# Gated-linear-attention and HGRN mixing with a convolutional gated feed-forward network

A Trainium2 kernel in raw Bass, and a series of changes to it. Each change is traced through the code, then its result is given.

The mixer runs four groups of 18 projection units; SP loads weights into `raw`, ScalarE rounds them into `w_hi`, VectorE subtracts to get `w_lo`, and PE forms each product from three matmuls into PSUM. Each group then handles three heads over four tiles of 128 tokens, each tile cut into two chunks of 64. ScalarE makes the decay factors in `exps`, VectorE multiplies keys in `times_k`, Pool multiplies queries in `times_q`, and PE runs `turn`, `score`, the state matmuls and `outputs`. Most head buffers have two sets picked by `h % 2`. Engines run separate programs, ordered only by counted semaphores through `wait_ge` and `then_inc`.

## The inputs

The reference program's inputs, by name, type and shape:

~~~text
x: float32 [1, 512, 1024]
c: float32 [1, 1024]
w_ada: float32 [1, 1024, 6144]
b_ada: float32 [1, 6144]
norm_mix_w: float32 [1, 1024]
w_in: float32 [1, 1024, 9232]
w_gk2: float32 [1, 16, 512]
b_gk2: float32 [1, 512]
gla_norm_w: float32 [1, 256]
hgrn_lb: float32 [2, 1024]
hgrn_norm_w: float32 [1, 128]
w_out: float32 [1, 1024, 1024]
norm_ffn_w: float32 [1, 1024]
w_up: float32 [1, 1024, 5632]
conv_w: float32 [1, 3, 5632]
conv_b: float32 [1, 5632]
w_down: float32 [1, 2816, 1024]
final_norm_w: float32 [1024]
~~~

## The kernel

This version passes the check below. Parts that the changes do not touch are left out, as marked.

~~~python
from contextlib import ExitStack
import concourse.bass as bass
from concourse import mybir
F32 = mybir.dt.float32
F32R = mybir.dt.float32r
BF16 = mybir.dt.bfloat16
U32 = mybir.dt.uint32
ALU = mybir.AluOpType
ACT = mybir.ActivationFunctionType
P = 128
D = 1024
T = 512
KT = D // P
TT = T // P
CHUNK = 64
NCH = T // CHUNK
GROUPS = 4
D_FF = 2816
FT = D_FF // P
GLA_QK, GLA_V, LOWRANK = 512, 1024, 16
GLA_DV = GLA_V // GROUPS
HGRN_DV = 128
LOGIT_NORM = 16.0
SCALE2 = 1.0 / 128
EPS = 1e-6
GQ, GK, GV, GG = 0, GLA_QK, 2 * GLA_QK, 2 * GLA_QK + GLA_V
GLR = GG + GLA_V
HQ = GLR + LOWRANK
HF, HI, HG, MA, MB = (HQ + i * D for i in range(1, 6))
VALUES = [(GV, 256), (GV + P, 256), (HI, 256), (HI + P, 256)]
REST = [(HF, 256), (HF + P, 256), (GG, 256), (GG + P, 256), (MA, 256), (MA + P, 256),
        (HQ, 256), (HQ + P, 256), (HG, 256), (HG + P, 256), (MB, 256), (MB + P, 256)]
UNITS_FIRST = VALUES + [(GQ, P), (GK, P)] + REST
UNITS = [(GQ, P), (GK, P)] + VALUES + REST
NU = len(UNITS)
U_MIX = 0
U_OUT = U_MIX + GROUPS * NU
U_UP = U_OUT + KT
U_DOWN = U_UP + 2 * FT
U_END = U_DOWN + FT
RING, RAW = 6, 3
AHEAD = 4
LAST = 18
S_A, S_HQ, S_B = 8, 12, 14
N_ACT, N_DVE = 16, 10
B_PROJ, B_MISC, B_STATE, B_O = 0, 2, 4, 6
V_BANKS = (0, 1, 4, 5)
OUT_BANKS = (0, 1, 4, 5)
TAKE_AFTER = (0, 1, 3, 5)
MISC_Z = 2
MISC_T = (2, 2, 3)
MISC_S = (3, 3, 2)
O_B = (6, 7, 2, 3)
GROUP_STATES = 3 * (TT - 1)
EARLY = 3 * P
M_LO = (7, 7, 8, 8, 8, 8, 9, 10)
V_BADA, V_NMIX, V_NFFN, V_CONVB, V_LB, V_BGK = 0, 48, 56, 64, 108, 124
V_TAP0, V_TAP1, V_TAP2 = 128, 172, 256
PIECES = KT // 2
SUMS_AFTER = {(0, 0): 1, (1, 2): 2, (3, 2): 3}
TURN_AFTER = {(0, 1): 1, (1, 3): 2, (3, 3): 3}
def slot(u):
    return u % RING
def raw_slot(u):
    return (u - AHEAD) % RAW
def raw_count(u):
    return (u - AHEAD) // RAW + 1
def act_count(n):
    return n + 1 if n < S_HQ else n - 1
def dve_count(n):
    return n - S_A + 1
def freed(n, first):
    m = n - RING
    if first and m < 4:
        return 4
    if m < 0:
        return 0
    for quad in (2, S_A, S_B):
        if quad <= m < quad + 4 and not (first and quad == 2):
            return quad + 4
    return m + 1
ADA_LOADS = {5: (0,), 6: (1,), 8: (2,), 9: (3,), 11: (4, 5), 15: (6,), 16: (7,)}
ADA_LOADS_FIRST = {8: (0,), 9: (1,), 10: (2,), 12: (3,), 14: (4,), 16: (5,), 17: (6,), 18: (7,)}
ADA_ROWS = (1, 2, 4, 5, 7, 8, 11, 15)
ADA_ROWS_FIRST = (5, 6, 7, 8, 11, 12, 13, 15)
HI_AT = {0: (2, 3, 4), 1: (5,), 3: (6,), 4: (7,), 6: (8, 9, 10), 7: (11,), 8: (12,), 9: (13,),
         12: (14, 15, 16), 13: (17,), 14: (18,), 15: (19,)}
HI_AT_FIRST = {1: (5,), 4: (6,), 5: (7, 8), 6: (9, 10), 7: (11,), 8: (12,), 9: (13,),
               12: (14, 15, 16), 13: (17,), 14: (18,), 15: (19,)}
def build(nc, x, c, w_ada, b_ada, norm_mix_w, w_in, w_gk2, b_gk2, gla_norm_w, hgrn_lb, hgrn_norm_w,
          w_out, norm_ffn_w, w_up, conv_w, conv_b, w_down, final_norm_w, out):
    ctx = ExitStack()
    with ctx:
        def sem(name):
            return ctx.enter_context(nc.semaphore(name))
        def sbuf(stack):
            def alloc(name, shape, dt=F32):
                return stack.enter_context(nc.sbuf_tensor(name, shape, dt))
            return alloc
# ... lines 100 to 182 left out
        gf_dram = nc.dram_tensor("gf_dram", [D], F32, kind="Internal").ap()
        xT_dram = nc.dram_tensor("xT_saved_dram", [P, KT, T], F32, kind="Internal").ap()
        ps = ctx.enter_context(nc.psum_tensor("ps", [P, 8, T], F32))
# ... lines 186 to 297 left out
        def unit_view(w):
            return w[0].rearrange("(k p) c -> p k c", p=P)
        win_v, wout_v, wup_v, wada_v = map(unit_view, (w_in, w_out, w_up, w_ada))
        wdown_v = w_down[0].rearrange("(f p) n -> f p n", p=P)
        def prod_wait(eng, g, n):
            m, gg = (n - 2, g) if n >= 2 else (n - 2 + NU, g - 1)
            if m < S_A:
                eng.wait_ge(taken_act, gg * N_ACT + act_count(m))
            else:
                eng.wait_ge(taken_dve, gg * N_DVE + dve_count(m))
        def u_of(w, t):
            if w == 0:
                return ps[:, B_STATE + t // 2, (t % 2) * 2 * P:(t % 2 + 1) * 2 * P]
            return ps[:, B_STATE + w - 1, t * P:(t + 1) * P]
        def by_chunk(ap, odd):
            return ap.rearrange("p (t c i) -> p t c i", c=2, i=CHUNK)[:, :, odd]
        def one_per_chunk(h, odd):
            return decay[:, h].rearrange("p (t c) -> p t c", c=2)[:, :, odd:odd + 1].to_broadcast([P, TT, CHUNK])
        block = ctx.enter_context(nc.Block())
        @block.sync
        def _(sp):
            sp.dma_start(c_row[:], c[0].rearrange("(r p) -> r p", p=P)).then_inc(c_in, 16)
            for t in range(TT):
                sp.dma_start(x_tok[:, t], x[0, t * P:(t + 1) * P, :]).then_inc(x_in[t], 16)
            for i in range(PIECES):
                if i >= 2:
                    sp.wait_ge(ada0_summed, i - 1)
# ... lines 325 to 332 left out
            def load(u, src, free):
                if free is not None:
                    sp.wait_ge(lo_made, free)
                sp.dma_start(raw[:, raw_slot(u)], src).then_inc(raw_in[raw_slot(u)], 16)
            def ada_loads(g, ms):
                for m in ms:
                    if isinstance(g, int) and m == 0:
                        sp.wait_ge(proj_done, 1)
                    elif not (isinstance(g, int) and m < 2):
                        sp.wait_ge(ada_used, g * 8 + m - 1)
                    sp.dma_start(ada_w[:, m % 2], wada_v[:, m, bass.ds(g * D + 2 * D, D)]
                                 ).then_inc(ada_in[m % 2], 16)
            def group_loads(g, first):
                for n in range(NU):
# ... lines 347 to 349 left out
                    if first and n == S_A:
                        sp.dma_start(gnw_b[:], gla_norm_w.to_broadcast([P, 2 * P])).then_inc(nw_in, 16)
                        sp.dma_start(hnw_b[:], hgrn_norm_w.to_broadcast([P, P])).then_inc(nw_in, 16)
                    if not (first and n < AHEAD):
                        load(u, win_v[:, :, bass.ds(g * step + c0, P)],
# ... lines 355 to 402 left out
        def _(pool):
# ... lines 404 to 412 left out
            pool.wait_ge(gk2_zero, 1)
            for j in range(4):
                pool.dma_start(gk2[32 * j:32 * j + LOWRANK, :], w_gk2[0]).then_inc(gk2_in, 16)
            pool.memset(scan_mask[:], 1.0).then_inc(mask_made, 1)
            pool.memset(causal[:], 1.0).then_inc(mask_made, 1)
            pool.wait_ge(mask_made, 2)
            pool.memset(scan_mask[:].rearrange("p (c t) -> p c t", t=CHUNK)[:, :, 0:1], 0.0).then_inc(mask_made, 1)
            pool.affine_select(out=causal[:], in_=causal[:], compare_op=ALU.is_ge, fill=0.0, base=0,
                               pattern=[[1, P]], channel_multiplier=-1).then_inc(mask_made, 1)
            pool.wait_ge(proj_done, 1)
            pool.memset(sT[:], 0.0).then_inc(mask_made, 1)
            def times_q(g, h, q):
                s = h % 2
                pool.wait_ge(exp_made, g * 15 + 5 * h + 4)
                pool.tensor_tensor(qs[:, s], qs[:, s], q, ALU.mult).then_inc(qq_made, 1)
                pool.wait_ge(exp_made, g * 15 + 5 * h + 5)
                pool.tensor_tensor(qx[:, s], by_chunk(qe[:, s], 1), by_chunk(q, 1), ALU.mult).then_inc(qd_made, 1)
                pool.tensor_tensor(by_chunk(qe[:, s], 1), by_chunk(qe[:, s], 1), one_per_chunk(h, 0), ALU.mult
                                   ).then_inc(qd_made, 1)
                pool.wait_ge(qd_made, g * 6 + 2 * h + 2)
                pool.tensor_tensor(qe[:, s], qe[:, s], q, ALU.mult).then_inc(qq_made, 1)
            def gate_mul(g, j):
                n = S_A + j if j < TT else S_B + j - TT
                pool.wait_ge(taken_act, g * N_ACT + act_count(n))
                pool.tensor_tensor(sg[:, j % 2, 0:2 * P], sg[:, j % 2, 0:2 * P], sg[:, j % 2, 2 * P:T], ALU.mult
                                   ).then_inc(sides_made, 1)
                pool.wait_ge(taken_dve, g * N_DVE + dve_count(n))
                pool.wait_ge(sides_made, g * 2 * TT + j + 1)
                pool.tensor_tensor(gate[:, j], gate[:, j], sg[:, j % 2, 0:2 * P], ALU.mult).then_inc(gated, 1)
            def both(g, t):
                pool.wait_ge(y_made, g * 3 * TT + TT + 2 * t + 2)
                pool.tensor_tensor(gate[:, t], gate[:, t], gate[:, TT + t], ALU.add).then_inc(summed, 1)
# ... lines 445 to 472 left out
        def _(act):
            def split_hi(u, count, free):
                act.wait_ge(raw_in[raw_slot(u)], count)
                if free is not None:
                    act.wait_ge(proj_done, free)
                act.activation(w_hi[:, slot(u)].rearrange("p k c -> p (k c)"),
                               raw[:, raw_slot(u)].rearrange("p k c -> p (k c)"), ACT.Copy).then_inc(hi_made, 1)
            def split_hi_g(g, n):
                u = U_MIX + n
                first = isinstance(g, int) and g == 0
                split_hi(u, (g * (NU // RAW) + raw_count(u)) * 16,
                         None if first and n < RING else g * NU + freed(n, first))
            act.wait_ge(rows_zero, 1)
            def row(dst, src, n):
                act.dma_start(rows[dst % P:dst % P + n, dst // P, :], src).then_inc(rows_in, 16)
            row(V_BADA, b_ada[0].rearrange("(r p) -> r p", p=P), 48)
            row(V_NMIX, norm_mix_w[0].rearrange("(r p) -> r p", p=P), 8)
# ... lines 490 to 500 left out
            for t in range(TT):
# ... lines 502 to 506 left out
                if t:
                    act.wait_ge(x_turned, 2 * t - 1)
                    act.activation(xT[:, 0:4, (t - 1) * P:t * P], ps[:, 2 + (2 * t - 2) % 4].rearrange("p (k c) -> p k c", c=P),
                                   ACT.Copy).then_inc(xT_made_act, 1)
            act.wait_ge(start_dve, 3)
            act.activation(rst[:, :], rst[:, :], ACT.Sqrt).then_inc(start_act, 1)
            act.wait_ge(x_turned, 2 * TT - 1)
            act.activation(xT[:, 0:4, (TT - 1) * P:], ps[:, 4].rearrange("p (k c) -> p k c", c=P),
                           ACT.Copy).then_inc(xT_made_act, 1)
            act.wait_ge(rb_done, 1)
            act.activation(rb[:], ps[:, 6], ACT.Copy).then_inc(rb_made, 1)
            def ada0_take(i):
                act.wait_ge(ada0_summed, i + 1)
                act.wait_ge(ada0_turned, i)
                act.activation(ada_row[:], ps[:, 7, 0:P], ACT.Copy).then_inc(ada0_row_made, 1)
            def first_hi(i):
                act.wait_ge(w_first_in[i], 32)
                act.activation(w_hi[:, 0:4, 2 * i:2 * i + 2].rearrange("p u k c -> p k u c"),
                               w_first[:, 2 * i:2 * i + 2], ACT.Copy).then_inc(hi_made, 1)
            ada0_take(0)
            first_hi(0)
# ... lines 528 to 537 left out
            act.activation(lbt[:, 1:3].rearrange("p a k -> p (a k)"), lbt[:, 1:3].rearrange("p a k -> p (a k)"),
                           ACT.Exp).then_inc(start_act, 1)
            act.wait_ge(lr_done, 1)
            act.activation(lrT[:, :], ps[:, B_MISC], ACT.Copy).then_inc(lr_taken, 1)
            def exps(g, h, inv):
                s = h % 2
                act.wait_ge(d_made, g * 6 + 2 * h + 2)
                if h == 2:
                    act.wait_ge(o_done, g * 3 + 1)
                else:
                    act.wait_ge(o_done, g * 3)
                act.activation(kp[:, s], d_last[:, s], ACT.Exp, scale=-inv).then_inc(exp_made, 1)
                act.activation(decay[:, h], bcum[:, s, CHUNK - 1::CHUNK], ACT.Exp, scale=inv).then_inc(exp_made, 1)
                act.activation(ks[:, s], d_ref[:, s], ACT.Exp, scale=-inv).then_inc(exp_made, 1)
                act.activation(qs[:, s], d_ref[:, s], ACT.Exp, scale=inv).then_inc(exp_made, 1)
                act.activation(qe[:, s], bcum[:, s], ACT.Exp, scale=inv).then_inc(exp_made, 1)
            def softplus(g):
                act.wait_ge(z_made, g + 1)
                act.activation(lg[:, 1], lg[:, 0], ACT.Abs).then_inc(soft_step, 1)
                act.wait_ge(soft_step, g * 3 + 1)
                act.activation(lg[:, 1], lg[:, 1], ACT.Exp, scale=-1.0).then_inc(soft_step, 1)
                act.wait_ge(soft_step, g * 3 + 2)
                act.activation(lg[:, 1], lg[:, 1], ACT.Ln, bias=one_c).then_inc(soft_step, 1)
            def take_kT(g, h):
                act.wait_ge(turned, g * 3 + h + 1)
                act.wait_ge(u_done, g * 3 + (1 if h == 2 else 0))
                act.activation(kT[:, h % 2].rearrange("p t c -> p (t c)"), ps[:, MISC_T[h]], ACT.Copy
                               ).then_inc(kT_made, 1)
            def gla_rms(g):
                act.wait_ge(o_done, g * 3 + 1)
                for t in range(TT):
                    act.wait_ge(sq_made, g * 12 + max(t - 1, 0))
                    act.activation(squares[:, (t % 2) * 2 * P:(t % 2 + 1) * 2 * P],
                                   ps[:, B_O + t // 2, (t % 2) * 2 * P:(t % 2 + 1) * 2 * P], ACT.Square,
                                   accum_out=rms[:, t:t + 1]).then_inc(sq_made, 1)
                root(g, 0, 0, TT, GLA_DV)
            def hgrn_rms(g):
                for i in range(2 * TT):
                    w, t = i // TT, i % TT
                    if t == 0:
                        act.wait_ge(o_done, g * 3 + 2 + w)
                    act.wait_ge(sq_made, g * 12 + TT + max(i - 3, 0))
                    act.activation(squares[:, (i % 4) * P:(i % 4 + 1) * P], ps[:, O_B[t], w * P:(w + 1) * P],
                                   ACT.Square, accum_out=rms[:, TT + i:TT + i + 1]).then_inc(sq_made, 1)
                root(g, 1, TT, 3 * TT, HGRN_DV)
                act.activation(cols[:, 62:63], one_c, ACT.Sigmoid)
            def root(g, i, a, b, dv):
                act.wait_ge(sq_made, g * 12 + b)
                act.wait_ge(y_made, g * 12)
                act.activation(rn[:, a:b], rms[:, a:b], ACT.Ln, bias=eps_c, scale=SCALE2 / dv).then_inc(rms_made, 1)
                act.wait_ge(rms_made, g * 2 + i + 1)
                act.activation(rn[:, a:b], rn[:, a:b], ACT.Exp, scale=-0.5).then_inc(rn_made, 1)
            def take_merged(g):
                act.wait_ge(xT_out, 16)
                act.wait_ge(mt_done, g * TT + TT)
                for i in range(2):
                    act.activation(merged[:, bass.ds(g * 2 + i, 1), :].rearrange("p a t -> p (a t)"),
                                   ps[:, B_STATE + i], ACT.Copy).then_inc(merged_made, 1)
            def merged_hi_early():
                act.wait_ge(merged_made, 6)
                act.wait_ge(proj_done, U_OUT - 1)
                for k in range(6):
                    act.activation(h_hi[:, k, 0:EARLY], merged[:, k, 0:EARLY], ACT.Copy).then_inc(m_hi_made, 1)
            def merged_hi_late(a, b):
                act.wait_ge(proj_done, U_OUT)
                act.activation(h_hi[:, a:b, EARLY:T], merged[:, a:b, EARLY:T], ACT.Copy).then_inc(m_hi_made, 1)
            def group(g, first, last):
                v0 = 0 if first else 2
                q0 = 4 if first else 0
                for n in range(NU):
# ... lines 608 to 611 left out
                    if n == 8:
                        for i in range(2):
                            act.wait_ge(sig_made, g * 4 + i + 1)
                            act.activation(lg[:, i], lg[:, i], ACT.Ln, bias=lb[:, bass.ds(g * 2 + i, 1)],
                                           scale=omlb[:, bass.ds(g * 2 + i, 1)]).then_inc(ln_made, 1)
                        take_kT(g, 0)
                    if n == 10:
                        exps(g, 1, 1.0)
                    if n == 11:
                        exps(g, 2, 1.0)
                    for m in (HI_AT_FIRST if first else HI_AT).get(n, ()):
                        split_hi_g(g, m)
                    if n == 3 and not first:
                        take_merged(g - 1)
                    if n == 12:
                        take_kT(g, 1)
                        take_kT(g, 2)
                    if n == 14:
                        gla_rms(g)
                    if n == 16:
                        hgrn_rms(g)
                    if last and n == 17:
                        merged_hi_early()
                    act.wait_ge(proj_done, g * NU + U_MIX + n + 1)
                    bank = ps[:, V_BANKS[n] if first and n < 4 else B_PROJ + (U_MIX + n) % 2]
                    if v0 <= n < v0 + 4:
                        act.activation(v[:, n - v0], bank, ACT.Copy).then_inc(taken_act, 1)
                    elif n == q0:
                        act.wait_ge(qq_made, g * 6)
                        act.activation(qry[:, 1], bank, ACT.Copy).then_inc(taken_act, 1)
                    elif n == q0 + 1:
                        act.wait_ge(kk_made, g * 6)
                        act.activation(key[:, 1], bank, ACT.Copy).then_inc(taken_act, 1)
                    elif n in (6, 7):
                        i = n - 6
# ... lines 647 to 649 left out
                        else:
                            act.wait_ge(kk_made, g * 6 + 2)
                        act.activation(lg[:, i], bank, ACT.Sigmoid).then_inc(sig_made, 1)
                        act.activation(key[:, i], bank, ACT.Sigmoid, scale=-1.0).then_inc(taken_act, 1)
                    elif S_HQ <= n < S_B:
                        act.wait_ge(qq_made, g * 6 + 2)
                        act.activation(qry[:, n - S_HQ], bank, ACT.Sigmoid).then_inc(sig_made, 1)
                    else:
# ... lines 658 to 668 left out
            def split_u(u):
                split_hi(u, 16 * raw_count(u), u - 5)
# ... lines 671 to 673 left out
            for k in (6, 7):
                act.activation(h_hi[:, k], ps[:, B_STATE + k - 6], ACT.Copy).then_inc(m_hi_made, 1)
            split_hi(U_OUT + 4, 16 * raw_count(U_OUT + 4), U_OUT)
            split_hi(U_OUT + 5, 16 * raw_count(U_OUT + 5), U_OUT)
            act.activation(cols[:, 62:63], one_c, ACT.Ln).then_inc(start_act, 1)
            for j in range(KT):
# ... lines 680 to 683 left out
                act.wait_ge(a_ffn_made, 1)
                act.activation(prod[:, KT + j], hres[:, j], ACT.Copy, scale=a_ffn[:, j:j + 1]).then_inc(ha_made, 1)
                if 1 <= j < KT - 1:
                    split_u(U_OUT + j + 5)
            act.wait_ge(ss2_done, 1)
            act.activation(rn2[:], ps[:, B_MISC], ACT.Ln, bias=eps_c, scale=1.0 / D).then_inc(rn2_step, 1)
            act.wait_ge(rn2_step, 1)
            act.activation(rn2[:], rn2[:], ACT.Exp, scale=-0.5).then_inc(rn2_step, 1)
            for k in range(KT):
                act.wait_ge(n_made, k + 1)
# ... lines 694 to 697 left out
            def conv_unit(r, m):
                u = U_UP + m
                if not (isinstance(r, int) and m < 2):
                    split_hi(u + AHEAD, (r * 2 + raw_count(u + AHEAD)) * 16, r * 6 + u + AHEAD - 5)
                ch = r * 3 + (m // 2) + (m % 2) * FT
                act.wait_ge(proj_done, r * 6 + u + 1)
                act.activation(conv[:, m], ps[:, m], ACT.Identity, bias=vecs[:, bass.ds(ch + V_CONVB, 1)],
                               scale=vecs[:, bass.ds(ch + V_TAP2, 1)]).then_inc(conv_a, 1)
            def silu_unit(r, m):
                act.wait_ge(conv_made, r * 6 + m + 1)
                act.activation(conv[:, m], conv[:, m], ACT.Silu).then_inc(gate_made, 1)
# ... lines 709 to 712 left out
            with act.Fori(1, 7) as r:
                for m in range(6):
                    act.wait_ge(prod_made, r * 3 + m // 2 - 2)
                    conv_unit(r, m)
                    if m % 2:
                        silu_unit(r, m - 1)
            def prod_hi(r, f, free, dst=None):
                act.wait_ge(prod_made, r * 6 + f + 1)
                act.wait_ge(proj_done, free)
                act.activation(dst if dst is not None else h_hi[:, f % 6], prod[:, bass.ds(r * 6 + f, 1), :].rearrange("p a t -> p (a t)"),
                               ACT.Copy).then_inc(p_hi_made, 1)
            act.wait_ge(prod_made, 19)
            for m in range(2):
# ... lines 726 to 731 left out
                act.activation(conv[:, m], ps[:, m], ACT.Identity, bias=vecs[:, V_CONVB + ch:V_CONVB + ch + 1],
                               scale=vecs[:, V_TAP2 + ch:V_TAP2 + ch + 1]).then_inc(conv_a, 1)
            act.wait_ge(conv_made, 43)
            act.activation(conv[:, 0], conv[:, 0], ACT.Silu).then_inc(gate_made, 1)
# ... lines 736 to 743 left out
            for t in range(TT):
# ... lines 745 to 748 left out
                act.wait_ge(frs_made, 2 * t + 2)
                act.activation(frs[:, t:t + 1], frs[:, t:t + 1], ACT.Sqrt, scale=float(D)).then_inc(fsq_made, 1)
                act.wait_ge(fsq_made, 3 * t + 3)
                if t < TT - 1:
# ... lines 753 to 761 left out
        def _(dve):
            def split_lo(u, count):
                dve.wait_ge(hi_made, count)
                dve.tensor_tensor(w_lo[:, slot(u)].rearrange("p k c -> p (k c)"),
                                  raw[:, raw_slot(u)].rearrange("p k c -> p (k c)"),
                                  w_hi[:, slot(u)].rearrange("p k c -> p (k c)").bitcast(F32),
                                  ALU.subtract).then_inc(lo_made, 1)
# ... lines 769 to 774 left out
            dve.wait_ge(start_dve, 1)
            dve.tensor_copy(c_rep[:], c_act.unsqueeze(2).to_broadcast([P, KT, 32])).then_inc(c_rep_made, 1)
            def ada0_finish(i):
                k0 = 2 * i
                def part(ap):
                    return ap.rearrange("p (a b) -> p a b", b=KT)[:, :, k0:k0 + 2]
                dve.wait_ge(ada0_turned, i + 1)
# ... lines 782 to 789 left out
            def x_scaled(k):
                if k >= 2:
                    dve.wait_ge(h_full_made, k - 1)
                    dve.wait_ge(h_lo_made, k - 1)
                dve.scalar_tensor_tensor(out=xs[:, k % 2], in0=xT[:, k], scalar=a_mix[:, k:k + 1], in1=rb[:],
                                         op0=ALU.mult, op1=ALU.mult).then_inc(xs_made, 1)
            def h_rest(k):
                dve.wait_ge(h_hi_made, k + 1)
                dve.scalar_tensor_tensor(out=h_lo[:, k], in0=xs[:, k % 2], scalar=ada[:, k:k + 1],
                                         in1=h_hi[:, k].bitcast(F32), op0=ALU.add, op1=ALU.subtract
                                         ).then_inc(h_lo_made, 1)
            def first_lo(i):
                dve.wait_ge(hi_made, i + 1)
                part = w_hi[:, 0:4, 2 * i:2 * i + 2].rearrange("p u k c -> p k u c")
                dve.tensor_tensor(w_lo[:, 0:4, 2 * i:2 * i + 2].rearrange("p u k c -> p k u c"),
                                  w_first[:, 2 * i:2 * i + 2], part.bitcast(F32), ALU.subtract).then_inc(lo_made, 1)
# ... lines 806 to 849 left out
            dve.wait_ge(start_dve, 9)
            dve.tensor_scalar(omlb, lb, -1.0, 1.0, ALU.mult, ALU.add).then_inc(start_dve, 1)
            dve.wait_ge(gk2_in, 4 * 16)
            def decays(g, h, b):
                b3 = bcum[:, b].rearrange("p (c t) -> p c t", t=CHUNK)
                if h:
                    dve.wait_ge(ln_made, g * 2 + h)
                dve.wait_ge(exp_made, g * 15 + (0, 0, 5)[h])
                src = lg[:, max(h - 1, 0)]
                dve.tensor_tensor_scan(bcum[:, b], scan_mask[:], src, 0.0, ALU.mult, ALU.add).then_inc(scan_made, 1)
                dve.wait_ge(scan_made, g * 3 + h + 1)
                for dst, at in ((d_last, CHUNK - 1), (d_ref, CHUNK // 2 - 1)):
                    dve.tensor_tensor(dst[:, b].rearrange("p (c t) -> p c t", t=CHUNK), b3,
                                      b3[:, :, at:at + 1].to_broadcast([P, NCH, CHUNK]),
                                      ALU.subtract).then_inc(d_made, 1)
            def times_k(g, h):
                s = h % 2
                def with_key(dst, e, view):
                    if h == 0:
                        return dve.tensor_tensor(dst, e, view(key[:, 1]), ALU.mult)
                    return dve.scalar_tensor_tensor(out=dst, in0=view(key[:, h - 1]),
                                                    scalar=omlb[:, bass.ds(g * 2 + (h - 1), 1)], in1=e,
                                                    op0=ALU.mult, op1=ALU.mult)
                def first_half(ap):
                    return by_chunk(ap, 0)
                def whole(ap):
                    return ap
                dve.wait_ge(exp_made, g * 15 + 5 * h + 2)
                d = decay[:, h].rearrange("p (t c) -> p t c", c=2)
                with_key(kx[:, s], first_half(kp[:, s]), first_half).then_inc(kd_made, 1)
                dve.tensor_tensor(decay2[:, h], d[:, :, 0], d[:, :, 1], ALU.mult).then_inc(kd_made, 1)
                dve.tensor_tensor(first_half(kp[:, s]), first_half(kp[:, s]), one_per_chunk(h, 1), ALU.mult
                                  ).then_inc(kd_made, 1)
                dve.wait_ge(kd_made, g * 9 + 3 * h + 3)
                with_key(kp[:, s], kp[:, s], whole).then_inc(kk_made, 1)
                dve.wait_ge(exp_made, g * 15 + 5 * h + 3)
                with_key(ks[:, s], ks[:, s], whole).then_inc(kk_made, 1)
            def mask_scores(g, h):
                dve.wait_ge(scored, g * 3 + h + 1)
                dve.wait_ge(o_done, g * 3 + (1 if h == 2 else 0))
                dve.wait_ge(sT_made, g * 3 + h)
                dve.memset(cols[:, 63:64], 0.0)
                dve.copy_predicated(sT[:, h % 2], causal[:].bitcast(U32).unsqueeze(1).to_broadcast([P, TT, P]),
                                    ps[:, MISC_S[h]].rearrange("p (t i) -> p t i", i=P)).then_inc(sT_made, 1)
            def states(g, w):
                dve.wait_ge(o_done, g * 3 + (1 if w else 0))
                dv = 2 * P if w == 0 else P
                side = slice((w == 2) * P, (w == 2) * P + dv)
                for t in range(TT - 1):
                    if t == 0:
                        dve.wait_ge(u_done, g * 3 + w + 1)
                        ins = dve.tensor_copy(state[:, 0, side], u_of(w, 0))
                    else:
                        dve.wait_ge(state_made, g * GROUP_STATES + (TT - 1) * w + t)
                        ins = dve.scalar_tensor_tensor(out=state[:, t, side], in0=state[:, t - 1, side],
                                                       scalar=decay2[:, w, t:t + 1], in1=u_of(w, t),
                                                       op0=ALU.mult, op1=ALU.add)
                    ins.then_inc(state_made, 1)
            def silu(g, i):
                dve.wait_ge(sig_made, g * 4 + 2 + i + 1)
                dve.tensor_tensor(qry[:, i], ps[:, B_PROJ + (U_MIX + S_HQ + i) % 2], qry[:, i], ALU.mult
                                  ).then_inc(taken_dve, 1)
            def weigh(g, n):
# ... lines 913 to 917 left out
                else:
                    dve.wait_ge(summed, g * TT)
                    ins = dve.tensor_tensor(gate[:, TT + n - S_B].rearrange("p (a b) -> p a b", b=P),
                                            bank.rearrange("p (a b) -> p a b", b=P),
                                            hnw_b[:].unsqueeze(1).to_broadcast([P, 2, P]), ALU.mult)
                ins.then_inc(taken_dve, 1)
            def gla_y(g, t):
                dve.wait_ge(rn_made, g * 2 + 1)
                dve.wait_ge(gated, g * 2 * TT + t + 1)
                dve.scalar_tensor_tensor(out=gate[:, t], in0=ps[:, B_O + t // 2, (t % 2) * 2 * P:(t % 2 + 1) * 2 * P],
                                         scalar=rn[:, t:t + 1], in1=gate[:, t], op0=ALU.mult, op1=ALU.mult
                                         ).then_inc(y_made, 1)
# ... lines 930 to 937 left out
            def ada_rows(g, m):
                dve.wait_ge(ada_in[m % 2], (g * 4 + m // 2 + 1) * 16)
                if m == 0:
                    dve.wait_ge(ada_summed, g)
                    ins = dve.tensor_scalar(ada_acc[:], ada_w[:, 0], c_act[:, 0:1], None, ALU.mult)
                else:
                    dve.wait_ge(ada_used, g * KT + m)
                    ins = dve.scalar_tensor_tensor(out=ada_acc[:], in0=ada_w[:, m % 2], scalar=c_act[:, m:m + 1],
                                                   in1=ada_acc[:], op0=ALU.mult, op1=ALU.add)
                ins.then_inc(ada_used, 1)
            def gla_z(g):
                dve.wait_ge(z_done, g + 1)
                dve.tensor_scalar(lg[:, 0], ps[:, MISC_Z], vecs[:, bass.ds(g + V_BGK, 1)], None, ALU.add
                                  ).then_inc(z_made, 1)
            def gla_decays(g):
                dve.wait_ge(soft_step, g * 3 + 3)
                dve.scalar_tensor_tensor(out=lg[:, 0], in0=lg[:, 0], scalar=0.0, in1=lg[:, 1],
                                         op0=ALU.min, op1=ALU.subtract).then_inc(la_made, 1)
                dve.wait_ge(la_made, g + 1)
                decays(g, 0, 0)
            def merged_lo_late(a, b, count):
                dve.wait_ge(m_hi_made, count)
                dve.tensor_tensor(h_lo[:, a:b, EARLY:T], merged[:, a:b, EARLY:T],
                                  h_hi[:, a:b, EARLY:T].bitcast(F32), ALU.subtract).then_inc(m_lo_made, 1)
            def group(g, first, last):
                if not first:
                    dve.wait_ge(z_done, g)
                dve.tensor_copy(gk2_g[:], gk2[:, bass.ds(g * P, P)]).then_inc(gk2_made, 1)
                if first:
                    dve.wait_ge(mask_made, 5)
                for n in range(NU):
                    if n == (4 if first else 2):
                        gla_z(g)
                    if n == (4 if first else 3):
                        gla_decays(g)
                    if n == 9:
                        states(g, 0)
                    if n == 15:
                        mask_scores(g, 1)
                        mask_scores(g, 2)
                        for t in range(TT):
                            gla_y(g, t)
                    for m in (HI_AT_FIRST if first else HI_AT).get(n, ()):
                        split_lo(U_MIX + m, g * NU + U_MIX + m + 1)
                        if m == 2 and not first:
                            hgrn_y(g - 1, TT - 1)
                    if first and n == 7:
                        dve.wait_ge(nw_in, 32)
                        for w_b in (gnw_b, hnw_b):
                            dve.tensor_scalar(w_b[:], w_b[:], qscale, None, ALU.mult).then_inc(nw_made, 1)
                        dve.wait_ge(nw_made, 2)
# ... lines 989 to 992 left out
                        mask_scores(g, 0)
                    if n == 9:
                        decays(g, 1, 1)
                    if n == 10:
                        decays(g, 2, 0)
                    if n == 11:
                        times_k(g, 1)
                        times_k(g, 2)
                    if n == 14:
                        states(g, 1)
                        states(g, 2)
                    rows_at = ADA_ROWS_FIRST if first else ADA_ROWS
                    if n in rows_at:
                        ada_rows(g, rows_at.index(n))
                    if n == 17:
                        dve.wait_ge(ada_summed, g + 1)
                        dve.tensor_tensor(ada[:, bass.ds(g * 8 + 16, 8)], ps[:, B_STATE + 1, 3 * P:3 * P + 8],
                                          vecs[:, bass.ds(g * 8 + V_BADA + 16, 8)], ALU.add).then_inc(ada_made, 1)
                    if last and n == NU - 1:
                        for k in range(6):
                            dve.wait_ge(m_hi_made, k + 1)
# ... lines 1014 to 1041 left out
            def take_token_major(t):
                dve.wait_ge(ht_done, t + 1)
                dve.tensor_copy(hres_tok[:, t].rearrange("p (a b) -> p a b", a=2),
                                ps[:, B_O - 2 * (t % 2):B_O - 2 * (t % 2) + 2]).then_inc(ht_made, 1)
# ... lines 1046 to 1058 left out
            def n_scaled(k):
                if k >= 2:
                    dve.wait_ge(n_lo_made, k - 1)
                dve.tensor_tensor(n_tmp[:, k % 2], prod[:, KT + k], rn2[:], ALU.mult).then_inc(n_made, 1)
# ... lines 1063 to 1084 left out
            def up_round(r, first):
                for m in range(6):
                    u = U_UP + m + AHEAD
                    if not (first and m < 2):
                        split_lo(u, r * 6 + u + 1)
                    taps(r, m, m, None)
# ... lines 1091 to 1093 left out
            def prod_lo(r, f, lo=None, hi=None):
                dve.wait_ge(p_hi_made, r * 6 + f + 1)
                if lo is None:
                    lo, hi = h_lo[:, f % 6], h_hi[:, f % 6]
                dve.tensor_tensor(lo, prod[:, bass.ds(r * 6 + f, 1), :].rearrange("p a t -> p (a t)"),
                                  hi.bitcast(F32), ALU.subtract).then_inc(p_lo_made, 1)
# ... lines 1100 to 1137 left out
        def _(pe):
            def three(dst, pairs, start=True, stop=True):
                n = len(pairs)
                for i, ((a_hi, a_lo), (b_hi, b_lo)) in enumerate(pairs):
                    pe.matmul(dst, a_hi, b_hi, start=start and i == 0, stop=False)
                    pe.matmul(dst, a_hi, b_lo, start=False, stop=False)
                    last = pe.matmul(dst, a_lo, b_hi, start=False, stop=stop and i == n - 1)
                return last
            def unit(u, bank):
                s = slot(u)
                return three(ps[:, bank], [((w_hi[:, s, k], w_lo[:, s, k]), (h_hi[:, k], h_lo[:, k]))
                                           for k in range(KT)])
# ... lines 1150 to 1174 left out
            def ada0_turn(i):
                pe.wait_ge(ada0_row_made, i + 1)
                pe.wait_ge(ada0_made, 2 * i)
                pe.transpose(ps[:, 3, 0:P], ada_row[:], ident[:]).then_inc(ada0_turned, 1)
# ... lines 1179 to 1187 left out
            def low_rank_part(half):
                for k in range(4 * half, 4 * half + 4):
                    pe.wait_ge(h_full_made, k + 1)
                    j = 32 * (k % 4)
                    last = pe.matmul(ps[j:j + 32, B_MISC], w_lr[:, k], h_full[:, k], start=half == 0, stop=half == 1)
                return last
            pe.wait_ge(vecs_made, 3)
            pe.wait_ge(xT_made_act, KT // 2)
# ... lines 1196 to 1206 left out
                                 start=k == 0, stop=k == KT - 1)
                    if k == KT - 1:
                        last.then_inc(proj_done, 1)
                    if (k, t) in SUMS_AFTER:
                        ada0_sums(SUMS_AFTER[k, t])
                    if (k, t) in TURN_AFTER:
                        ada0_turn(TURN_AFTER[k, t])
            def turn(g, h):
                pe.wait_ge(kk_made, g * 6 + 2 * h + 1)
                for t in range(TT):
                    last = pe.transpose(ps[:, MISC_T[h], t * P:(t + 1) * P], kp[:, h % 2, t * P:(t + 1) * P], ident[:])
                last.then_inc(turned, 1)
            def score(g, h):
                pe.wait_ge(kk_made, g * 6 + 2 * h + 2)
                pe.wait_ge(qq_made, g * 6 + 2 * h + 1)
                pe.wait_ge(qd_made, g * 6 + 2 * h + 1)
                half = CHUNK // 2
                for t in range(TT):
                    for j in range(0, P, half):
                        i = slice(t * P + j, t * P + (j // CHUNK + 1) * CHUNK)
                        last = pe.matmul(ps[j:j + half, MISC_S[h], i], ks[:, h % 2, t * P + j:t * P + j + half],
                                         qs[:, h % 2, i], start=True, stop=True)
                    for j in range(0, CHUNK, half):
                        last = pe.matmul(ps[j:j + half, MISC_S[h], t * P + CHUNK:(t + 1) * P],
                                         kx[:, h % 2, t, j:j + half], qx[:, h % 2, t], start=True, stop=True)
                last.then_inc(scored, 1)
            def tile_states(g, ws):
# ... lines 1234 to 1237 left out
                for w in ws:
                    dv = slice(0, 2 * P) if w == 0 else slice((w + 1) * P, (w + 2) * P)
                    for t in range(TT - 1):
                        last = pe.matmul(u_of(w, t), kT[:, w % 2, t], v[:, t, dv], start=True, stop=True)
                    last.then_inc(u_done, 1)
            def outputs(g, hs):
                h = hs[-1]
                pe.wait_ge(sT_made, g * 3 + h + 1)
                pe.wait_ge(qq_made, g * 6 + 2 * h + 2)
                pe.wait_ge(state_made, g * GROUP_STATES + (TT - 1) * (h + 1))
                pe.wait_ge(y_made, g * 12 + (TT if h else 0))
# ... lines 1249 to 1269 left out
            def low_rank(g):
                pe.wait_ge(gk2_made, g + 1)
                pe.wait_ge(lr_taken, 1)
                pe.wait_ge(sT_made, g * 3)
                pe.wait_ge(y_made, g * 12)
                pe.matmul(ps[:, MISC_Z], gk2_g[:], lrT[:], start=True, stop=True).then_inc(z_done, 1)
# ... lines 1276 to 1373 left out
            def up_unit(r, m, b):
                pe.wait_ge(lo_made, r * 6 + U_UP + b + 1)
                return unit(U_UP + m, m)
# ... lines 1377 to 1388 left out
            def down(a_hi, a_lo, u, t, half, start=False, stop=False):
                s = slot(u)
                tok = slice(t * P, (t + 1) * P)
                cols_ = slice(4 * half, 4 * half + 4)
                return three(ps[:, 2 * t + half].rearrange("p (a b) -> p a b", b=P),
                             [((a_hi[:, tok], a_lo[:, tok]),
                               (w_hi[:, s, cols_], w_lo[:, s, cols_]))], start=start, stop=stop)
# ... lines 1396 to 1405 left out
            def down_unit(r, m):
                pe.wait_ge(lo_made, r * 6 + U_DOWN + m + 1)
                pe.wait_ge(p_lo_made, r * 6 + m + 1)
                for t in range(TT):
                    for half in range(2):
                        last = down(h_hi[:, m % 6], h_lo[:, m % 6], U_DOWN + m, t, half)
                last.then_inc(proj_done, 1)
# ... lines 1413 to 1424 left out
_INS = ["x", "c", "w_ada", "b_ada", "norm_mix_w", "w_in", "w_gk2", "b_gk2", "gla_norm_w", "hgrn_lb",
        "hgrn_norm_w", "w_out", "norm_ffn_w", "w_up", "conv_w", "conv_b", "w_down", "final_norm_w"]
def kernel(**inputs):
# ... lines 1428 to 1432 left out
    for name in _INS:
        a = np.ascontiguousarray(inputs[name])
        arrays[f"in_{name}_dram"] = a
        args.append(nc.dram_tensor(f"in_{name}_dram", a.shape, mybir.dt.from_np(a.dtype), kind="ExternalInput").ap())
    out = nc.dram_tensor("out_dram", (1, T, D), F32, kind="ExternalOutput").ap()
# ... lines 1438 to 1441 left out
~~~

## The check

Each version is built for the chip and then run in the instruction-level simulator with its race detector on. The run must end, and the outputs must be finite and agree with the reference within bounds. A version can fail by a data race (a PSUM bank conflict among them), a semaphore race, a deadlock, NaN or inf, wrong values, a read of memory that it has not written, or a refusal by the build. The simulator fills memory that was never written with NaN and refuses most reads of bytes that still belong to an earlier tile.

## Change 1, to the kernel above

~~~diff
--- before.py
+++ after.py
@@ -52,6 +52,7 @@
 MISC_S = (3, 3, 2)
 O_B = (6, 7, 2, 3)
 GROUP_STATES = 3 * (TT - 1)
+CARRIED = (TT - 1) * P
 EARLY = 3 * P
 M_LO = (7, 7, 8, 8, 8, 8, 9, 10)
 V_BADA, V_NMIX, V_NFFN, V_CONVB, V_LB, V_BGK = 0, 48, 56, 64, 108, 124
@@ -311,8 +312,9 @@
             return ps[:, B_STATE + w - 1, t * P:(t + 1) * P]
         def by_chunk(ap, odd):
             return ap.rearrange("p (t c i) -> p t c i", c=2, i=CHUNK)[:, :, odd]
-        def one_per_chunk(h, odd):
-            return decay[:, h].rearrange("p (t c) -> p t c", c=2)[:, :, odd:odd + 1].to_broadcast([P, TT, CHUNK])
+        def one_per_tile(h, odd, t0):
+            d = decay[:, h].rearrange("p (t c) -> p t c", c=2)
+            return d[:, t0:t0 + TT - 1, odd:odd + 1].to_broadcast([P, TT - 1, CHUNK])
         block = ctx.enter_context(nc.Block())
         @block.sync
         def _(sp):
@@ -427,10 +429,10 @@
                 pool.tensor_tensor(qs[:, s], qs[:, s], q, ALU.mult).then_inc(qq_made, 1)
                 pool.wait_ge(exp_made, g * 15 + 5 * h + 5)
                 pool.tensor_tensor(qx[:, s], by_chunk(qe[:, s], 1), by_chunk(q, 1), ALU.mult).then_inc(qd_made, 1)
-                pool.tensor_tensor(by_chunk(qe[:, s], 1), by_chunk(qe[:, s], 1), one_per_chunk(h, 0), ALU.mult
-                                   ).then_inc(qd_made, 1)
+                second = by_chunk(qe[:, s], 1)[:, 1:TT]
+                pool.tensor_tensor(second, second, one_per_tile(h, 0, 1), ALU.mult).then_inc(qd_made, 1)
                 pool.wait_ge(qd_made, g * 6 + 2 * h + 2)
-                pool.tensor_tensor(qe[:, s], qe[:, s], q, ALU.mult).then_inc(qq_made, 1)
+                pool.tensor_tensor(qe[:, s, P:T], qe[:, s, P:T], q[:, P:T], ALU.mult).then_inc(qq_made, 1)
             def gate_mul(g, j):
                 n = S_A + j if j < TT else S_B + j - TT
                 pool.wait_ge(taken_act, g * N_ACT + act_count(n))
@@ -546,11 +548,11 @@
                     act.wait_ge(o_done, g * 3 + 1)
                 else:
                     act.wait_ge(o_done, g * 3)
-                act.activation(kp[:, s], d_last[:, s], ACT.Exp, scale=-inv).then_inc(exp_made, 1)
+                act.activation(kp[:, s, 0:CARRIED + CHUNK], d_last[:, s, 0:CARRIED + CHUNK], ACT.Exp, scale=-inv).then_inc(exp_made, 1)
                 act.activation(decay[:, h], bcum[:, s, CHUNK - 1::CHUNK], ACT.Exp, scale=inv).then_inc(exp_made, 1)
                 act.activation(ks[:, s], d_ref[:, s], ACT.Exp, scale=-inv).then_inc(exp_made, 1)
                 act.activation(qs[:, s], d_ref[:, s], ACT.Exp, scale=inv).then_inc(exp_made, 1)
-                act.activation(qe[:, s], bcum[:, s], ACT.Exp, scale=inv).then_inc(exp_made, 1)
+                act.activation(qe[:, s, CHUNK:T], bcum[:, s, CHUNK:T], ACT.Exp, scale=inv).then_inc(exp_made, 1)
             def softplus(g):
                 act.wait_ge(z_made, g + 1)
                 act.activation(lg[:, 1], lg[:, 0], ACT.Abs).then_inc(soft_step, 1)
@@ -561,7 +563,7 @@
             def take_kT(g, h):
                 act.wait_ge(turned, g * 3 + h + 1)
                 act.wait_ge(u_done, g * 3 + (1 if h == 2 else 0))
-                act.activation(kT[:, h % 2].rearrange("p t c -> p (t c)"), ps[:, MISC_T[h]], ACT.Copy
+                act.activation(kT[:, h % 2, 0:TT - 1].rearrange("p t c -> p (t c)"), ps[:, MISC_T[h], 0:CARRIED], ACT.Copy
                                ).then_inc(kT_made, 1)
             def gla_rms(g):
                 act.wait_ge(o_done, g * 3 + 1)
@@ -872,16 +874,18 @@
                                                     op0=ALU.mult, op1=ALU.mult)
                 def first_half(ap):
                     return by_chunk(ap, 0)
+                def carried(ap):
+                    return ap[:, 0:CARRIED]
                 def whole(ap):
                     return ap
                 dve.wait_ge(exp_made, g * 15 + 5 * h + 2)
                 d = decay[:, h].rearrange("p (t c) -> p t c", c=2)
                 with_key(kx[:, s], first_half(kp[:, s]), first_half).then_inc(kd_made, 1)
                 dve.tensor_tensor(decay2[:, h], d[:, :, 0], d[:, :, 1], ALU.mult).then_inc(kd_made, 1)
-                dve.tensor_tensor(first_half(kp[:, s]), first_half(kp[:, s]), one_per_chunk(h, 1), ALU.mult
-                                  ).then_inc(kd_made, 1)
+                first = first_half(kp[:, s])[:, 0:TT - 1]
+                dve.tensor_tensor(first, first, one_per_tile(h, 1, 0), ALU.mult).then_inc(kd_made, 1)
                 dve.wait_ge(kd_made, g * 9 + 3 * h + 3)
-                with_key(kp[:, s], kp[:, s], whole).then_inc(kk_made, 1)
+                with_key(kp[:, s, 0:CARRIED], kp[:, s, 0:CARRIED], carried).then_inc(kk_made, 1)
                 dve.wait_ge(exp_made, g * 15 + 5 * h + 3)
                 with_key(ks[:, s], ks[:, s], whole).then_inc(kk_made, 1)
             def mask_scores(g, h):
@@ -1213,7 +1217,7 @@
                         ada0_turn(TURN_AFTER[k, t])
             def turn(g, h):
                 pe.wait_ge(kk_made, g * 6 + 2 * h + 1)
-                for t in range(TT):
+                for t in range(TT - 1):
                     last = pe.transpose(ps[:, MISC_T[h], t * P:(t + 1) * P], kp[:, h % 2, t * P:(t + 1) * P], ident[:])
                 last.then_inc(turned, 1)
             def score(g, h):
~~~

The change limits the carried-state work on `qe`, `kp` and `kT` to the tiles it treats as needed, without altering any wait. Two things are to be checked: whether the in-place multiplies on `second` and `first` cannot overwrite `qe` and `kp` bytes that the `qx` and `kx` products are still reading, and whether every later reader of `qe`, `kp` and `kT` stays inside the written columns.

In `times_q` the `qx` product reads `by_chunk(qe[:, s], 1)`, the second 64 columns of all four tiles. Next in Pool's program the multiply on `second` overwrites those of tiles 1 to 3. The wait on `qd_made` for `g * 6 + 2 * h + 2` stands after that multiply, so read and overwrite have issue order only. The old multiply walked the same 256 elements as the read; this one starts 64 elements into that walk. At group 0, head 0 the write to `qe` is unordered: a data race. `first` overwrites `kp` behind the `kx` read with the same gap, a second race of the same kind.

The printed readers stay in bounds: `qx` starts at column 64 with the `qe` writes, `kx` ends at 448 with the `kp` writes, `turn` ends at 384.

By the Trainium skill's GPSIMD Engine Reference a core finishes its share of one instruction before starting the next, so a chip takes no harm on `qe`; the detector's rule is broken.

Verdict: it fails with a data race.

Result: the version failed with a data race.

~~~text
RaceCondition: Single-core race (core 0)
WRITE(qe) without proper synchronization with prior op READ(qe) which is Pool instruction #22, but this WRITE is only synchronized with Pool instructions through #20.
Prior Instruction I-539 :  PL TensorTensor wait:S[exp_made]>=5 out=[dt.float32@qx_set:[[512, 128], [1, 256]]] in=[dt.float32@qe_set+64:[[1024, 128], [128, 4], [1, 64]], dt.float32@qry_set+576:[[1024, 128], [128, 4], [1, 64]]] op=AluOpType.mult  update:S[qd_made]++1
Current Instruction I-540 :  PL TensorTensor out=[dt.float32@qe_set+192:[[1024, 128], [128, 3], [1, 64]]] in=[dt.float32@qe_set+192:[[1024, 128], [128, 3], [1, 64]], dt.float32@decay_set+2:[[24, 128], [2, 3], [0, 64]]] op=AluOpType.mult  update:S[qd_made]++1
~~~

## Change 2, to the kernel above

~~~diff
--- before.py
+++ after.py
@@ -52,6 +52,7 @@
 MISC_S = (3, 3, 2)
 O_B = (6, 7, 2, 3)
 GROUP_STATES = 3 * (TT - 1)
+CARRIED = (TT - 1) * P
 EARLY = 3 * P
 M_LO = (7, 7, 8, 8, 8, 8, 9, 10)
 V_BADA, V_NMIX, V_NFFN, V_CONVB, V_LB, V_BGK = 0, 48, 56, 64, 108, 124
@@ -311,8 +312,9 @@
             return ps[:, B_STATE + w - 1, t * P:(t + 1) * P]
         def by_chunk(ap, odd):
             return ap.rearrange("p (t c i) -> p t c i", c=2, i=CHUNK)[:, :, odd]
-        def one_per_chunk(h, odd):
-            return decay[:, h].rearrange("p (t c) -> p t c", c=2)[:, :, odd:odd + 1].to_broadcast([P, TT, CHUNK])
+        def one_per_tile(h, odd, t0):
+            d = decay[:, h].rearrange("p (t c) -> p t c", c=2)
+            return d[:, t0:t0 + TT - 1, odd:odd + 1].to_broadcast([P, TT - 1, CHUNK])
         block = ctx.enter_context(nc.Block())
         @block.sync
         def _(sp):
@@ -427,10 +429,11 @@
                 pool.tensor_tensor(qs[:, s], qs[:, s], q, ALU.mult).then_inc(qq_made, 1)
                 pool.wait_ge(exp_made, g * 15 + 5 * h + 5)
                 pool.tensor_tensor(qx[:, s], by_chunk(qe[:, s], 1), by_chunk(q, 1), ALU.mult).then_inc(qd_made, 1)
-                pool.tensor_tensor(by_chunk(qe[:, s], 1), by_chunk(qe[:, s], 1), one_per_chunk(h, 0), ALU.mult
-                                   ).then_inc(qd_made, 1)
+                pool.wait_ge(qd_made, g * 6 + 2 * h + 1)
+                second = by_chunk(qe[:, s], 1)[:, 1:TT]
+                pool.tensor_tensor(second, second, one_per_tile(h, 0, 1), ALU.mult).then_inc(qd_made, 1)
                 pool.wait_ge(qd_made, g * 6 + 2 * h + 2)
-                pool.tensor_tensor(qe[:, s], qe[:, s], q, ALU.mult).then_inc(qq_made, 1)
+                pool.tensor_tensor(qe[:, s, P:T], qe[:, s, P:T], q[:, P:T], ALU.mult).then_inc(qq_made, 1)
             def gate_mul(g, j):
                 n = S_A + j if j < TT else S_B + j - TT
                 pool.wait_ge(taken_act, g * N_ACT + act_count(n))
@@ -546,11 +549,11 @@
                     act.wait_ge(o_done, g * 3 + 1)
                 else:
                     act.wait_ge(o_done, g * 3)
-                act.activation(kp[:, s], d_last[:, s], ACT.Exp, scale=-inv).then_inc(exp_made, 1)
+                act.activation(kp[:, s, 0:CARRIED + CHUNK], d_last[:, s, 0:CARRIED + CHUNK], ACT.Exp, scale=-inv).then_inc(exp_made, 1)
                 act.activation(decay[:, h], bcum[:, s, CHUNK - 1::CHUNK], ACT.Exp, scale=inv).then_inc(exp_made, 1)
                 act.activation(ks[:, s], d_ref[:, s], ACT.Exp, scale=-inv).then_inc(exp_made, 1)
                 act.activation(qs[:, s], d_ref[:, s], ACT.Exp, scale=inv).then_inc(exp_made, 1)
-                act.activation(qe[:, s], bcum[:, s], ACT.Exp, scale=inv).then_inc(exp_made, 1)
+                act.activation(qe[:, s, CHUNK:T], bcum[:, s, CHUNK:T], ACT.Exp, scale=inv).then_inc(exp_made, 1)
             def softplus(g):
                 act.wait_ge(z_made, g + 1)
                 act.activation(lg[:, 1], lg[:, 0], ACT.Abs).then_inc(soft_step, 1)
@@ -561,7 +564,7 @@
             def take_kT(g, h):
                 act.wait_ge(turned, g * 3 + h + 1)
                 act.wait_ge(u_done, g * 3 + (1 if h == 2 else 0))
-                act.activation(kT[:, h % 2].rearrange("p t c -> p (t c)"), ps[:, MISC_T[h]], ACT.Copy
+                act.activation(kT[:, h % 2, 0:TT - 1].rearrange("p t c -> p (t c)"), ps[:, MISC_T[h], 0:CARRIED], ACT.Copy
                                ).then_inc(kT_made, 1)
             def gla_rms(g):
                 act.wait_ge(o_done, g * 3 + 1)
@@ -872,16 +875,19 @@
                                                     op0=ALU.mult, op1=ALU.mult)
                 def first_half(ap):
                     return by_chunk(ap, 0)
+                def carried(ap):
+                    return ap[:, 0:CARRIED]
                 def whole(ap):
                     return ap
                 dve.wait_ge(exp_made, g * 15 + 5 * h + 2)
                 d = decay[:, h].rearrange("p (t c) -> p t c", c=2)
                 with_key(kx[:, s], first_half(kp[:, s]), first_half).then_inc(kd_made, 1)
                 dve.tensor_tensor(decay2[:, h], d[:, :, 0], d[:, :, 1], ALU.mult).then_inc(kd_made, 1)
-                dve.tensor_tensor(first_half(kp[:, s]), first_half(kp[:, s]), one_per_chunk(h, 1), ALU.mult
-                                  ).then_inc(kd_made, 1)
+                dve.wait_ge(kd_made, g * 9 + 3 * h + 1)
+                first = first_half(kp[:, s])[:, 0:TT - 1]
+                dve.tensor_tensor(first, first, one_per_tile(h, 1, 0), ALU.mult).then_inc(kd_made, 1)
                 dve.wait_ge(kd_made, g * 9 + 3 * h + 3)
-                with_key(kp[:, s], kp[:, s], whole).then_inc(kk_made, 1)
+                with_key(kp[:, s, 0:CARRIED], kp[:, s, 0:CARRIED], carried).then_inc(kk_made, 1)
                 dve.wait_ge(exp_made, g * 15 + 5 * h + 3)
                 with_key(ks[:, s], ks[:, s], whole).then_inc(kk_made, 1)
             def mask_scores(g, h):
@@ -1213,7 +1219,7 @@
                         ada0_turn(TURN_AFTER[k, t])
             def turn(g, h):
                 pe.wait_ge(kk_made, g * 6 + 2 * h + 1)
-                for t in range(TT):
+                for t in range(TT - 1):
                     last = pe.transpose(ps[:, MISC_T[h], t * P:(t + 1) * P], kp[:, h % 2, t * P:(t + 1) * P], ident[:])
                 last.then_inc(turned, 1)
             def score(g, h):
~~~

The change narrows the carried-state work on `qe`, `kp` and `kT` and adds a wait before each in-place multiply by `one_per_tile`. Two things are to be checked: whether the new `qd_made` and `kd_made` counts are reached exactly when the `qx` and `kx` products have finished reading, and whether every later reader of `qe`, `kp` and `kT` stays inside the written columns.

Each head adds two `qd_made` increments, six a group: the `qx` product, then the multiply on `second`. The wait for `g * 6 + 2 * h + 2` closes each head, so `g * 6 + 2 * h` have landed when the next begins. `second` is issued behind the new wait, so only the `qx` product can raise the count to `g * 6 + 2 * h + 1`. `kd_made` gets three a head, nine a group, with `kx` first and `decay2` second. The Trainium skill's PSUM page gives VectorE a strict FIFO queue, so `g * 9 + 3 * h + 1` is reached by `kx`. Both producers stand ahead of their waits, so neither wait can stall.

`exps` writes `qe` 64:512; `qx` and `second` read from 64 on, the last multiply 128:512. `states` makes three states, one for each tile after the first, so tile 0 has no carried state for `qe` to meet. `kp` is written 0:448; `kx` ends at 448, the last product and `turn` at 384. `take_kT` copies those 384 columns, and the state matmuls use `kT` for `t in range(TT - 1)`.

Verdict: it passes the check.

Result: the version passed the check.

## Change 3, on top of change 2

~~~diff
--- before.py
+++ after.py
@@ -883,7 +883,6 @@
                 d = decay[:, h].rearrange("p (t c) -> p t c", c=2)
                 with_key(kx[:, s], first_half(kp[:, s]), first_half).then_inc(kd_made, 1)
                 dve.tensor_tensor(decay2[:, h], d[:, :, 0], d[:, :, 1], ALU.mult).then_inc(kd_made, 1)
-                dve.wait_ge(kd_made, g * 9 + 3 * h + 1)
                 first = first_half(kp[:, s])[:, 0:TT - 1]
                 dve.tensor_tensor(first, first, one_per_tile(h, 1, 0), ALU.mult).then_inc(kd_made, 1)
                 dve.wait_ge(kd_made, g * 9 + 3 * h + 3)
~~~

The change removes the `kd_made` wait that stood in `times_k` before the in-place multiply of `first`. Two things are to be checked: whether that multiply cannot overwrite `kp` bytes that the `kx` product is still reading, and whether the remaining `kd_made` wait orders the last `kp` product after every earlier access to the columns it rewrites.

In `times_k` the `kx` product reads `first_half(kp[:, s])`, the first 64 columns of each of four tiles. The `decay2` product follows, then the multiply on `first`, which writes `kp` columns 0:64, 128:192 and 256:320, 192 of the 256 columns that `kx` reads. `kx` increments `kd_made`, but from the `exp_made` wait above it down to `first` the program holds no wait at all. At group 0, head 0 the write to `kp` therefore has only issue order behind the read. That is a write after read with no semaphore between, and unlike the first kernel's multiply, which wrote the same 256 columns that `kx` reads, it covers only part of them: a data race on `kp`.

The remaining wait, for `g * 9 + 3 * h + 3`, counts `kx`, `decay2` and `first`, all three of the head. The last product rewrites 0:384 behind it, so that product is ordered; the wait merely stands too late for `first`.

The Trainium skill's VectorE page reports that one intervening VectorE op removed the same-engine staleness it measured, and `decay2` is such an op. What breaks is the detector's rule, not anything shown to harm a chip.

Verdict: it fails with a data race.

Result: the version failed with a data race.

~~~text
RaceCondition: Single-core race (core 0)
WRITE(kp) without proper synchronization with prior op READ(kp) which is DVE instruction #69, but this WRITE is only synchronized with DVE instructions through #66.
Prior Instruction I-2294 : DVE TensorTensor wait:S[exp_made]>=2 out=[dt.float32@kx_set:[[512, 128], [1, 256]]] in=[dt.float32@kp_set:[[1024, 128], [128, 4], [1, 64]], dt.float32@key_set+512:[[1024, 128], [128, 4], [1, 64]]] op=AluOpType.mult  update:S[kd_made]++1
Current Instruction I-2296 : DVE TensorTensor out=[dt.float32@kp_set:[[1024, 128], [128, 3], [1, 64]]] in=[dt.float32@kp_set:[[1024, 128], [128, 3], [1, 64]], dt.float32@decay_set+1:[[24, 128], [2, 3], [0, 64]]] op=AluOpType.mult  update:S[kd_made]++1
~~~

## Change 4, on top of change 2

~~~diff
--- before.py
+++ after.py
@@ -421,6 +421,8 @@
             pool.memset(scan_mask[:].rearrange("p (c t) -> p c t", t=CHUNK)[:, :, 0:1], 0.0).then_inc(mask_made, 1)
             pool.affine_select(out=causal[:], in_=causal[:], compare_op=ALU.is_ge, fill=0.0, base=0,
                                pattern=[[1, P]], channel_multiplier=-1).then_inc(mask_made, 1)
+            pool.wait_ge(mask_made, 4)
+            pool.memset(causal[0:CHUNK, CHUNK:P], 0.0).then_inc(mask_made, 1)
             pool.wait_ge(proj_done, 1)
             pool.memset(sT[:], 0.0).then_inc(mask_made, 1)
             def times_q(g, h, q):
@@ -428,12 +430,7 @@
                 pool.wait_ge(exp_made, g * 15 + 5 * h + 4)
                 pool.tensor_tensor(qs[:, s], qs[:, s], q, ALU.mult).then_inc(qq_made, 1)
                 pool.wait_ge(exp_made, g * 15 + 5 * h + 5)
-                pool.tensor_tensor(qx[:, s], by_chunk(qe[:, s], 1), by_chunk(q, 1), ALU.mult).then_inc(qd_made, 1)
-                pool.wait_ge(qd_made, g * 6 + 2 * h + 1)
-                second = by_chunk(qe[:, s], 1)[:, 1:TT]
-                pool.tensor_tensor(second, second, one_per_tile(h, 0, 1), ALU.mult).then_inc(qd_made, 1)
-                pool.wait_ge(qd_made, g * 6 + 2 * h + 2)
-                pool.tensor_tensor(qe[:, s, P:T], qe[:, s, P:T], q[:, P:T], ALU.mult).then_inc(qq_made, 1)
+                pool.tensor_tensor(qe[:, s], qe[:, s], q, ALU.mult).then_inc(qq_made, 1)
             def gate_mul(g, j):
                 n = S_A + j if j < TT else S_B + j - TT
                 pool.wait_ge(taken_act, g * N_ACT + act_count(n))
@@ -549,7 +546,7 @@
                     act.wait_ge(o_done, g * 3 + 1)
                 else:
                     act.wait_ge(o_done, g * 3)
-                act.activation(kp[:, s, 0:CARRIED + CHUNK], d_last[:, s, 0:CARRIED + CHUNK], ACT.Exp, scale=-inv).then_inc(exp_made, 1)
+                act.activation(kp[:, s], d_last[:, s], ACT.Exp, scale=-inv).then_inc(exp_made, 1)
                 act.activation(decay[:, h], bcum[:, s, CHUNK - 1::CHUNK], ACT.Exp, scale=inv).then_inc(exp_made, 1)
                 act.activation(ks[:, s], d_ref[:, s], ACT.Exp, scale=-inv).then_inc(exp_made, 1)
                 act.activation(qs[:, s], d_ref[:, s], ACT.Exp, scale=inv).then_inc(exp_made, 1)
~~~

The change reduces the `qe` work in `times_q` to one full-width multiply, computes `kp` over all columns, and clears a block of `causal` with an additional `mask_made` increment. Two things are to be checked: whether `qd_made` still reaches the count that `score` awaits before reading `qx`, and whether every `qe` column that `times_q` multiplies has been written by `exps`.

In the version it starts from, `times_q` raises `qd_made` twice a head, with the `qx` product and the multiply on `second`. The diff deletes both lines. `score` keeps `pe.wait_ge(qd_made, g * 6 + 2 * h + 1)`, which is 1 for group 0, head 0, and still reads `qx`. `times_q` now supplies neither the count nor the data, so `score` would stall there. That is a second fault, and it shows only once the other engines have run out of work.

The fifth activation of `exps` is still `act.activation(qe[:, s, CHUNK:T], bcum[:, s, CHUNK:T], ACT.Exp, scale=inv)`, which fills columns 64:512. The new multiply reads `qe[:, s]`, columns 0:512. Its one wait, `exp_made` at `g * 15 + 5 * h + 5`, is met by the five activations of head 0 and depends on nothing from `score`.

Pool therefore runs the multiply while PE waits, and reads columns 0:64 of `qe`, which `exps` has not written. Widening `kp` to all columns does nothing for `qe`. The read is of memory this kernel never gave to `qe` as data.

Verdict: it reads memory that it has not written, or goes out of bounds.

Result: the version read memory that it had not written, or went out of bounds.

~~~text
RuntimeError: Attempt to read data for sbuf tensor qe (id: 41) accessed memory that's potentially conflicting with
  - w_first (line 99, 
~~~
